# A change to a kernel

A Trainium2 kernel in raw Bass. Each change is traced through the code before it is run; then its result is given, and at the end why.

## The inputs

From the reference program:

~~~python
D_MODEL = 1024
BATCH = 1
SEQ = 256
DEPTH = 2
CHUNK = 64
N_MIXERS = 2
N_LAYERS_A = (DEPTH + N_MIXERS - 1) // N_MIXERS
N_LAYERS_B = DEPTH // N_MIXERS
CONV_A_WIDTH = 31
CONV_B_WIDTH = 3
N_GROUPS = 4
EXPERTS_PER_GROUP = 8
N_EXPERTS = N_GROUPS * EXPERTS_PER_GROUP
TOP_K = 2
D_EXPERT = D_MODEL // 2
ROUTE_BLOCK = 128
ALPHA = (2.0 * DEPTH) ** 0.25
BETA = (8.0 * DEPTH) ** -0.25
LN_EPS = 1e-5
HEAD_DIM = 64
ROPE_THETA = 10000.0
A_HEADS = 8
A_CONFIGS = ((128, 1), (512, 4), (2048, 16))
B_HEADS = 8
B_KV_HEADS = 2
B_WINDOW = 128
C_HEADS = 8
IDX_HEADS = 8
IDX_DIM = 64
TOPK_MAX = 256
QUERY_BLOCK = 128
BAND_BLOCK = 128
D_FF = 2816
DN_ALPHA = (2 * DEPTH) ** 0.25
DN_BETA = (8 * DEPTH) ** -0.25
A_W = A_HEADS * HEAD_DIM
B_QW = B_HEADS * HEAD_DIM
B_KW = B_KV_HEADS * HEAD_DIM
C_W = C_HEADS * HEAD_DIM
D_IN = sum(IN_SIZES)
_drawn_inputs = setup_inputs
def setup_inputs(seed=0):
    out = dict(first_inputs(seed))
    for name, value in second_inputs(seed + 1).items():
        if name != "x":
            out[name + "_2"] = value
    return out
def setup_inputs(seed=0):
    import zlib
    import numpy as np
    out = dict(_drawn_inputs(seed))
    spreads = {}
    factors = {'a_b_in': 6.142,
     'a_b_dw': 4.054,
     'a_ln_g': 15.743,
     'a_ln_b': 15.8,
     'a_b_out': 8.837,
     'r_b_group': 11.284,
     'r_b_expert': 7.376,
     'sink_b_2': 23.839,
     'mix_ln_b': 2.694,
     'ffn_ln_g': 2.783,
     'ffn_ln_b': 2.968}
    for name, (base, spread) in spreads.items():
        noise = np.random.default_rng([zlib.crc32(name.encode()), seed]).standard_normal(out[name].shape)
        drawn = base * np.exp(spread * noise) if base else spread * noise
        out[name] = __import__('jax').numpy.asarray(drawn.astype(out[name].dtype))
    for name, factor in factors.items():
        out[name] = (out[name] * factor).astype(out[name].dtype)
    return out
~~~

## The kernel

This version passes the check below. Parts that the changes do not touch are left out, as marked.

~~~python
from contextlib import ExitStack
import numpy as np
import concourse.bass as bass
from concourse import mybir
F32 = mybir.dt.float32
F32R = mybir.dt.float32r
U32 = mybir.dt.uint32
I32 = mybir.dt.int32
ALU = mybir.AluOpType
ACT = mybir.ActivationFunctionType
AX = mybir.AxisListType.X
P = 128
T = 256
D = 1024
KC = 8
E = 32
F = 512
DFF = 2816
DEPTH = 2
ALPHA = (2.0 * DEPTH) ** 0.25
EPS = 1e-5
NEG = -1e30
GONE = -3e38
CW = 31
SLOT = 2048
NSLOT = 6
AREA = 14080
UNITS = 3
AHEAD = 2
C_ID, C_PERM, C_MA, C_MB, C_MC, C_IO, C_IG, C_INV, C_TRI, C_I5 = 0, 128, 256, 640, 1024, 1408, 1440, 1472, 1473, 1601
NCONST = 2113
CAP = 64
TWO_PI = 2.0 * np.pi
def split_const(value, parts, bits):
    out, rest = [], float(value)
    for _ in range(parts - 1):
        e = np.floor(np.log2(abs(rest))) + 1
        q = 2.0 ** (e - bits)
        c = np.floor(rest / q) * q
        out.append(float(c))
        rest -= c
    return out + [float(np.float32(rest))]
def constants():
# ... lines 44 to 64 left out
    c[:, C_INV] = np.tile(inv.astype(np.float32), 4)
# ... lines 66 to 68 left out
class Queue:
    def __init__(self, sem):
        self.sem, self.n, self.ops, self.seen = sem, 0, [], {}
    def wait(self, *tokens):
        for tok in tokens:
            if tok is None:
                continue
            if isinstance(tok, list):
                self.wait(*tok)
                continue
            sem, v = tok
            if self.seen.get(id(sem), 0) < v:
                self.seen[id(sem)] = v
                self.ops.append(lambda e, sem=sem, v=v: e.wait_ge(sem, v))
    def do(self, fn, *waits, mark=True):
        self.wait(*waits)
        if not mark:
            self.ops.append(fn)
            return None
        self.n += 1
        self.ops.append(lambda e, fn=fn: fn(e).then_inc(self.sem, 1))
        return (self.sem, self.n)
    def dma(self, out, in_, sem, *waits):
        self.wait(*waits)
        self.ops.append(lambda e: e.dma_start(out, in_).then_inc(sem[0], 16))
        sem[1] += 16
        return (sem[0], sem[1])
    def emit(self, e):
        for op in self.ops:
            op(e)
# ... lines 99 to 101 left out
        def keep(name, make):
            if name not in kept:
                kept[name] = ctx.enter_context(make())
            return kept[name]
# ... lines 106 to 112 left out
def script(nc, I, out, keep, order, keep_fences, learning):
    if True:
        sb = lambda name, shape, dt=F32: keep(name, lambda: nc.sbuf_tensor(name, shape, dt))
        sem = lambda name: keep("sem_" + name, lambda: nc.semaphore(name))
        dsem = lambda name: [sem(name), 0]
        PE, V, S, G, SP = (Queue(sem(n)) for n in ("pe", "ve", "ac", "po", "sy"))
# ... lines 119 to 141 left out
        YB = [keep(f"y{i}", lambda i=i: nc.psum_tensor(f"y{i}", [P, 512], F32)) for i in range(4)]
        WB = [keep(f"w{i}", lambda i=i: nc.psum_tensor(f"w{i}", [P, 512], F32)) for i in range(4)]
        y_read = [None] * 4
        w_read = [None] * 4
        w_next = [0]
        def bank():
            i = w_next[0] % 4
            w_next[0] += 1
            PE.wait(w_read[i])
            return i, WB[i]
        def area(off, *shape):
            n = int(np.prod(shape))
            assert off + n <= AREA, (off, shape)
            a = arena[:, off:off + n]
            if len(shape) == 1:
                return a
            names = "abcd"[:len(shape)]
            return a.rearrange(f"p ({' '.join(names)}) -> p {' '.join(names)}",
                               **{k: s for k, s in zip(names, shape)})
# ... lines 161 to 176 left out
        def block(src, k, n):
            view = lambda r: r[:, 0:k * n].rearrange("p (k n) -> p k n", k=k)
            i, r, tok = piece((view, src.rearrange("(k p) n -> p k n", p=P)))
            return i, view(r), tok
# ... lines 181 to 187 left out
        def make_unit(i):
# ... lines 189 to 207 left out
            unit_made.append((flat(0), flat(1), tl, s))
        def unit(key, src, k, n, cut, shape, last):
            if learning:
                order.append((key, src, k, n, cut, shape, last))
            i = unit_at[0]
            unit_at[0] += 1
            assert order[i][0] == key
            stop = min([f for f in fences if f > i] + [len(order)])
            while len(unit_made) < min(i + 1 + AHEAD, stop):
                make_unit(len(unit_made))
            wh, wl, tok, s = unit_made[i]
            PE.wait(tok)
            return wh, wl, s
        def done(s, tok):
            unit_pe[s] = tok
        def mm(o, l, r, start, stop, mark=False, **kw):
            return PE.do(lambda e: e.matmul(o, l, r, start=start, stop=stop, **kw), mark=mark)
        def tr(o, i, idn, mark=False):
            return PE.do(lambda e: e.transpose(o, i, idn), mark=mark)
# ... lines 227 to 234 left out
        def put(tile, at, name, ap, n):
            rows[name] = tile * P + at
            return (G if tile else SP).dma(vrows[at:at + n, tile, :], ap, s_v[tile])
# ... lines 238 to 283 left out
        wi, b = bank()
        tk = tr(b[:, 0:nv[0]], vrows[0:nv[0], 0, :], const[0:nv[0], 0:nv[0]], mark=True)
        t_col0 = V.do(lambda e, b=b: e.tensor_copy(cols[:, 0, 0:nv[0]], b[:, 0:nv[0]]), tk)
        w_read[wi] = t_col0
        def other_cols():
            wi, b = bank()
            PE.wait(t1, t2, t3, t4)
            for j in range(1, 5):
                tk = tr(b[:, (j - 1) * P:(j - 1) * P + nv[j]], vrows[0:nv[j], j, :], const[0:nv[j], 0:nv[j]], mark=(j == 4))
            for j in range(1, 5):
                tv = V.do(lambda e, j=j: e.tensor_copy(cols[:, j, 0:nv[j]], b[:, (j - 1) * P:(j - 1) * P + nv[j]]), tk)
            w_read[wi] = tv
# ... lines 296 to 298 left out
        def dw(j, f):
            r = j * 8 + f
            return cols[:, 3 + r // 124, r % 124:r % 124 + 1]
# ... lines 302 to 342 left out
        def ada_steps(n):
            while n and jobs:
                n -= 1
                try:
                    next(jobs[0])
                except StopIteration:
                    jobs.pop(0)
        def ada_inputs():
            for g in range(4):
                src = I["ada_b"][1:2, :].rearrange("o (c g n) -> o g c n", c=3, g=4)[:, g, :, :]
                t_ab[0] = S.dma(bias[32 * g:32 * g + 32, 1, :, :], src.to_broadcast([32, 3, 512]), s_ab,
                                *[(q.sem, q.n) for q in (PE, V, S, G)])
            t_ca[0] = V.do(lambda e: e.tensor_copy(cact, ca.unsqueeze(2).to_broadcast([P, KC, 32])),
                           *[(q.sem, q.n) for q in (PE, V, S, G)])
        def spread(l, which, *waits):
            PE.wait(mod_done[("row", l, which)])
            for h in range(2):
                wi, b = bank()
                p = 64 * which + 32 * h
                tk = mm(b[:, :], ones[p:p + 1, :], grow[p:p + 1, l, :], True, True, mark=True)
                tv = V.do(lambda e, b=b, h=h: e.tensor_scalar(gb[:, h * 512:(h + 1) * 512], b[:, :], 1.0, None, ALU.add), tk)
                w_read[wi] = tv
            return tv
        SHM, SCM, GM, SHF, SCF, GF = range(6)
        mvec = lambda l, w: mcol[:, l, 8 * w:8 * w + 8]
        def fold(gcol, bcol, l, sc, sh, *waits):
            if sc is None:
                V.do(lambda e: e.tensor_copy(ab[:, 0, :], gcol), *waits)
                return V.do(lambda e: e.tensor_copy(ab[:, 1, :], bcol))
            t = V.do(lambda e: e.tensor_scalar(ab[:, 2, :], mvec(l, sc), 1.0, None, ALU.add), *waits)
            if gcol is None:
                V.do(lambda e: e.tensor_copy(ab[:, 0, :], ab[:, 2, :]), t)
                return V.do(lambda e: e.tensor_copy(ab[:, 1, :], mvec(l, sh)))
            V.do(lambda e: e.tensor_tensor(ab[:, 0, :], ab[:, 2, :], gcol, ALU.mult), t)
            t = V.do(lambda e: e.tensor_tensor(ab[:, 3, :], ab[:, 2, :], bcol, ALU.mult))
            return V.do(lambda e: e.tensor_tensor(ab[:, 1, :], ab[:, 3, :], mvec(l, sh), ALU.add), t)
        ht_rd = [None, None]
        def to_feature(src, t_src, t_ab, t_free):
            toks = []
            for f in range(0, KC, 2):
# ... lines 383 to 404 left out
                Q = V if u else G
# ... lines 406 to 418 left out
        def load_ln(gsrc, bsrc, last=False):
            def load():
                SP.dma(lnp[:, 0, :], gsrc.to_broadcast([P, D]), s_ln, lnp_free[0])
                t_ln[0] = SP.dma(lnp[:, 1, :], bsrc.to_broadcast([P, D]), s_ln)
                if not last:
                    t_ln[0] = S.do(lambda e: e.activation(lnp[:, :, :], lnp[:, :, :], ACT.Copy, scale=ALPHA), t_ln[0])
            ln_plan[:] = [len(released) + NSLOT + 3, load]
        def layer_norm(t_y, gate):
# ... lines 427 to 450 left out
            def rest():
                for t in range(2):
                    tg = G.do(lambda e, t=t: e.tensor_tensor(xa[:, t, :], vv[:, t, :], lnp[:, 0, :], ALU.mult), tx[t], t_ln[0])
                    tg = G.do(lambda e, t=t: e.tensor_tensor(xa[:, t, :], xa[:, t, :], lnp[:, 1, :], ALU.add), tg)
                lnp_free[0] = tg
                xa_tok[0] = tg
            return tx, rest
        def proj(dst, u, t_h):
            wh, wl, s_ = u
            for kc in range(KC):
                PE.wait(t_h[kc])
                for i, (a, z) in enumerate(((wh, hh), (wh, hl), (wl, hh))):
                    tk = mm(dst, a[:, kc * P:(kc + 1) * P], z[:, kc, :], kc == 0 and i == 0, kc == KC - 1 and i == 2,
                            mark=(kc == KC - 1 and i == 2))
            done(s_, tk)
            return tk
        def cunit(name, src, c0, q, n=256):
            return unit((name, c0), src[:, c0:c0 + n], KC, n, lambda w: w[:, :, q * P:(q + 1) * P], (KC, P),
                        q == n // P - 1)
# ... lines 470 to 483 left out
        def out_rows(name, src, t_z, started=False):
            for k in range(KC):
                j, q = divmod(k, 2)
                u = unit((name, j), src[256 * j:256 * j + 256, :], 2, D, lambda w, q=q: w[:, q, :], (D,), q == 1)
                ty = rows_unit(k, KC, u, hh[:, k, :], hl[:, k, :], t_z[k], started)
            return ty
        def split(hi, lo, src, *waits):
            th = S.do(lambda e: e.copy(hi, src), *waits)
            return [th, G.do(lambda e: e.tensor_tensor(lo, src, hi.bitcast(F32), ALU.subtract), th)]
        t_rope, t_sink = [], []
# ... lines 494 to 511 left out
        def mixer_a(t_h):
# ... lines 513 to 523 left out
            def tap(Q, j, f):
# ... lines 525 to 534 left out
                elif j == 0:
                    t_acc[f] = Q.do(lambda e: e.tensor_scalar(acc[:, f, :], uT[:, f, 0:T], dw(0, f), col("a_b_dw", f),
                                                              ALU.mult, ALU.add), tu[f], tz)
                else:
                    t_acc[f] = Q.do(lambda e: e.scalar_tensor_tensor(acc[:, f, :], uT[:, f, j:j + T], dw(j, f),
                                                                     acc[:, f, :], ALU.mult, ALU.add), t_acc[f])
            def conv(Q, *fs):
                beside[Q is V][0].extend([lambda j=j, f=f: tap(Q, j, f) for j in range(CW) for f in fs])
            for f in range(KC):
                j, q = divmod(f, 2)
                wi, b = bank()
                proj(b[:, 0:T], cunit("a_in", I["a_w_in"][0], 256 * j, q), t_h)
                tk = proj(b[:, T:2 * T], cunit("a_in", I["a_w_in"][0], D + 256 * j, q), t_h)
                r = f % 4
                ts = S.do(lambda e, b=b, f=f, r=r: e.activation(tmp[:, r, :], b[:, T:2 * T], ACT.Sigmoid,
                                                                bias=col("a_b_in", 8 + f)), tk, tmp_rd[r])
                tv = V.do(lambda e, b=b, f=f, r=r: e.scalar_tensor_tensor(
                    uT[:, f, 30:30 + T], b[:, 0:T], col("a_b_in", f), tmp[:, r, :], ALU.add, ALU.mult), ts, tk)
                w_read[wi] = tv
                tmp_rd[r] = tv
                tu.append(tv)
                if f == 0:
                    rotary_tables()
# ... lines 558 to 562 left out
            for todo, _ in beside:
                while todo:
                    todo.pop(0)()
            t_free = tk
            ada_steps(16)
            low_by[0] = V
            wi, b = bank()
            PE.wait(*t_acc, t_ones)
            for f in range(KC):
                tk = mm(b[:, 0:T], ones[:, :], acc[:, f, :], f == 0, f == KC - 1, mark=(f == KC - 1))
            td, tq = [], []
            for f in range(KC):
                td.append(V.do(lambda e, f=f, b=b: e.scalar_tensor_tensor(acc[:, f, :], b[:, 0:T], -1.0 / D, acc[:, f, :],
                                                                     ALU.mult, ALU.add), tk))
                tq.append(S.do(lambda e, f=f: e.activation(sq[:, f, :], acc[:, f, :], ACT.Square), td[-1], prod_rd[f]))
            w_read[wi] = td[-1]
            wi, b = bank()
            for f in range(KC):
                PE.wait(tq[f])
# ... lines 582 to 588 left out
            tg = G.do(lambda e: e.tensor_tensor(rsd, var, nhalf.to_broadcast([P, 2]), ALU.pow), tv, t_nh)
            wi, b = bank()
            PE.wait(tg)
            for t in range(2):
# ... lines 593 to 596 left out
            for f in range(KC):
                tv = V.do(lambda e, f=f: e.tensor_tensor(acc[:, f, :], acc[:, f, :], tmp[:, 1, :], ALU.mult), tg)
                ts = S.do(lambda e, f=f: e.activation(sq[:, f, :], acc[:, f, :], ACT.Silu, bias=col("a_ln_b", f),
                                                      scale=col("a_ln_g", f)), tv, tk)
                tzs.append(split(hh[:, f, :], hl[:, f, :], sq[:, f, :], ts, t_free))
            for t in range(2):
                for h in range(2):
# ... lines 604 to 606 left out
        def mixer_b(t_h):
# ... lines 608 to 615 left out
            for f in range(KC):
                j, q = divmod(f, 2)
                wi, b = bank()
                proj(b[:, 0:T], cunit("b_in", src, D + 256 * j, q), t_h)
                tk = proj(b[:, T:2 * T], cunit("b_in", src, 2 * D + 256 * j, q), t_h)
                r = f % 4
                ta = S.do(lambda e, b=b, r=r: e.copy(tmp[:, r, :], b[:, 0:T]), tk, tmp_rd[r])
                tv = V.do(lambda e, b=b, f=f, r=r: e.tensor_tensor(uT[:, f, 2:2 + T], b[:, T:2 * T], tmp[:, r, :], ALU.mult), ta)
                w_read[wi] = tv
                tmp_rd[r] = tv
                wi, b = bank()
                tk = proj(b[:, 0:T], cunit("b_in", src, 256 * j, q), t_h)
                ta = S.do(lambda e, b=b, f=f: e.copy(gbT[:, f, :], b[:, 0:T]), tk)
                w_read[wi] = ta
                w = lambda i, f=f: col("b_w_dw", i * 8 + f)
                tv = V.do(lambda e, f=f, w=w: e.tensor_scalar(zT[:, f, :], uT[:, f, 0:T], w(0), None, ALU.mult), tv, tz)
                for i in (1, 2):
                    tv = V.do(lambda e, f=f, w=w, i=i: e.scalar_tensor_tensor(
                        zT[:, f, :], uT[:, f, i:i + T], w(i), zT[:, f, :], ALU.mult, ALU.add), tv)
                tzf.append(V.do(lambda e, f=f: e.tensor_tensor(zT[:, f, :], zT[:, f, :], gbT[:, f, :], ALU.mult), tv, ta))
                ada_steps(1)
            ada_steps(8)
            tzs = [split(hh[:, f, :], hl[:, f, :], zT[:, f, :], tzf[f], tk) for f in range(KC)]
            return out_rows("b_out", I["b_w_out"][0], tzs)
        def moe(l, t_h):
# ... lines 641 to 665 left out
            twr = V.do(lambda e: e.tensor_tensor(wrl, wr[:, l, :, :], wrh.bitcast(F32), ALU.subtract), th)
            wi, b = bank()
            PE.wait(t_m, t_ones, twr, *t_h)
            for t in range(2):
# ... lines 670 to 679 left out
            for t in range(2):
                v(lambda e, t=t: e.max(m8[:, t, 0, :], lg[:, t, 0:8]))
                v(lambda e, t=t: e.max_index(ix[:, t, 0, :], m8[:, t, 0, :], lg[:, t, 0:8]))
                tv = v(lambda e, t=t: e.tensor_scalar(sc[:, t, 0:1], m8[:, t, 0, 0:1], -1.0, None, ALU.mult))
# ... lines 684 to 688 left out
                v(lambda e, t=t: e.tensor_tensor(lg[:, t, 8:40], lg[:, t, 8:40], pen[:, t, :], ALU.add))
                v(lambda e, t=t: e.max(m8[:, t, 1, :], lg[:, t, 8:40]))
                v(lambda e, t=t: e.max_index(ix[:, t, 1, :], m8[:, t, 1, :], lg[:, t, 8:40]))
                tv = v(lambda e, t=t: e.tensor_scalar(sc[:, t, 0:1], m8[:, t, 1, 0:1], -1.0, None, ALU.mult), ts)
# ... lines 693 to 701 left out
                to_ = v(lambda e, t=t: e.tensor_tensor(oo[:, t, :], oh[:, t, 0, :], oh[:, t, 1, :], ALU.add))
            wi, b = bank()
            PE.wait(to_)
            tri = const[:, C_TRI:C_TRI + P]
# ... lines 706 to 713 left out
            for r in range(3):
                v(lambda e, r=r: e.tensor_scalar(blk_n[:, 1 + 32 * r:33 + 32 * r], cnt[:, :], float(CAP * (r + 1)), None,
                                                 ALU.is_gt))
            v(lambda e: e.tensor_reduce(most, cnt[:, :], AX, ALU.max))
            t_blk = v(lambda e: e.tensor_scalar(blk_n[:, 0:1], most, float(CAP), None, ALU.is_gt))
            for t in range(2):
# ... lines 720 to 723 left out
            v(lambda e: e.scalar_tensor_tensor(slot, sc[:, :, 0:2], float(CAP), rk.rearrange("p (t j) -> p t j", t=2),
                                               ALU.mult, ALU.add) if False else
              e.scalar_tensor_tensor(slot.rearrange("p (t j) -> p t j", t=2), sc[:, :, 0:2], float(CAP),
                                     rk.rearrange("p (t j) -> p t j", t=2), ALU.mult, ALU.add))
# ... lines 728 to 756 left out
            def gather(g, kc):
                u = g % 2
                wi, b = bank()
                PE.wait(t_S[g])
                for t in range(2):
# ... lines 762 to 764 left out
                if kc % 2:
                    tv = V.do(lambda e, b=b: e.tensor_scalar(xg[:, u, kc, :], b[:, :], ab[:, 0, kc:kc + 1],
                                                             ab[:, 1, kc:kc + 1], ALU.mult, ALU.add), tk, x_done.get(g - 2))
                else:
                    tv = S.do(lambda e, b=b: e.activation(xg[:, u, kc, :], b[:, :], ACT.Identity, bias=ab[:, 1, kc:kc + 1],
                                                          scale=ab[:, 0, kc:kc + 1]), tk, x_done.get(g - 2))
                w_read[wi] = tv
                t_xg.setdefault(g, []).append(tv)
            x_done = {}
            hd_t, he_t, ye_t, ct_t = {}, {}, {}, {}
            hd_rd, he_rd, ye_rd, ct_rd = [None] * 2, [None] * 2, [None] * 2, [None] * 2
            def up(e_):
                g, u, x0 = e_ // 8, (e_ // 8) % 2, CAP * (e_ % 8)
                wi, b = bank()
                PE.wait(*t_xg[g])
                for h in range(4):
# ... lines 781 to 798 left out
            def turn(e_):
                i = e_ % 2
                wi, b = bank()
                PE.wait(hd_t[e_])
                for c in range(2):
# ... lines 804 to 807 left out
                if e_ % 2 == 0:
                    g, u, x0 = e_ // 8, (e_ // 8) % 2, CAP * (e_ % 8)
                    i = (e_ // 2) % 2
                    wi, b = bank()
                    PE.wait(t_C[g])
                    for t in range(2):
                        tk = tr(b[:, t * P:(t + 1) * P], Cg[:, u, t, x0:x0 + P], ident, mark=(t == 1))
                    if e_ % 8 == 6:
                        c_rd[u] = tk
                    ct_t[e_ // 2] = S.do(lambda e, b=b, i=i: e.copy(ct[:, i, :], b[:, 0:T]), tk, ct_rd[i])
                    w_read[wi] = ct_t[e_ // 2]
            def down(e_):
                i = e_ % 2
                wi, b = bank()
                PE.wait(he_t[e_])
                for h in range(2):
# ... lines 824 to 833 left out
                for dh in range(2):
                    Q, nm = (S, "copy") if e_ % 2 else (V, "tensor_copy")
                    o = ye[p0:p0 + 64, pr, dh, :]
                    src = b[64 * dh:64 * dh + 64, :]
                    if e_ % 2:
                        tv = S.do(lambda e, o=o, src=src: e.copy(o, src), tk, ye_rd[pr])
                    else:
                        tv = V.do(lambda e, o=o, src=src: e.tensor_copy(o, src), tk, ye_rd[pr])
                w_read[wi] = tv
# ... lines 843 to 876 left out
            for i in range(UNITS):
                unit_pe[i] = tk[1]
            fences.append(len(order)) if learning else None
            return tk
        def late(l, t_blk, Sg, Cg, xg, hd, he, ye, ct, sc):
# ... lines 882 to 890 left out
            def loads(e):
                x = at[id(e)]
                n = 0
                for h in range(4):
                    dst = ring[:, h, :].rearrange("p (k u n) -> p k u n", k=2, u=2)
                    for q, nm in enumerate(("e_w_gate", "e_w_up")):
                        src = I[nm][l].rearrange("e (h k p) n -> p h e k n", h=4, p=P)[:, h, bass.ds(x, 1), :, :]
                        e.dma_start(dst[:, :, q, :], src[:, 0, :, :]).then_inc(late_dma, 16)
                for h in range(2):
                    dst = ring[:, 4 + h, :].rearrange("p (k n) -> p k n", k=2)
                    src = I["e_w_down"][l].rearrange("e (h k p) n -> p h e k n", h=2, p=P)[:, h, bass.ds(x, 1), :, :]
                    e.dma_start(dst, src[:, 0, :, :]).then_inc(late_dma, 16)
            t_w = (late_dma, 160)
            for t in range(2):
# ... lines 905 to 955 left out
            def walk(q, who, body):
                def run(e):
                    e.wait_ge(*t_blk)
                    any_ = e.value_load(blk_n[0:1, 0:1], min_val=0, max_val=1)
                    with e.If(any_ != 0):
                        for tok in before:
                            e.wait_ge(*tok)
                        with e.Fori(0, 3) as r:
                            with e.Fori(0, E) as x:
# ... lines 965 to 970 left out
                                with e.If(here != 0):
                                    at[id(e)] = x
                                    body(e)
                                    if who is None:
# ... lines 975 to 977 left out
                                        for s_ in late_go:
                                            e.sem_inc(s_, 1)
                                    else:
                                        e.drain().then_inc(late_in, 1)
                                        e.wait_ge(late_go[who], 1)
                                        e.sem_clear(late_go[who])
                q.ops.append(run)
            walk(SP, None, loads)
            walk(PE, 0, pe.emit)
# ... lines 987 to 989 left out
        def ffn(name, win, wout, t_h):
# ... lines 991 to 993 left out
            def down(k):
                j, q = divmod(k, 2)
                r = k % 4
                u = unit((name, "o", j), wout[256 * j:256 * j + 256, :], 2, D, lambda w, q=q: w[:, q, :], (D,), q == 1)
                ty = rows_unit(k, 22, u, zsp[:, r, 0, :], zsp[:, r, 1, :], th[k])
                zrd[r] = ty[1]
                return ty
            for k in range(22):
                j, q = divmod(k, 2)
                wi, b = bank()
                proj(b[:, 0:T], cunit(name, win, 256 * j, q), t_h)
                tk = proj(b[:, T:2 * T], cunit(name, win, DFF + 256 * j, q), t_h)
# ... lines 1006 to 1014 left out
        def hybrid(l, t_h):
            W = I["w_in_2"][l]
            o = 0
            def take(*shape):
                nonlocal o
                a = area(o, *shape)
                o += int(np.prod(shape))
                return a
# ... lines 1023 to 1027 left out
            gates = [take(KC, T), take(KC, T)]
            sm = take(4, 384)
            isc = take(384)
            pt = take(2, 384)
            maskc = take(384)
            stt = take(2, 2, 4)
            mT = vv[:, :, :].rearrange("p a (b t) -> p (a b) t", t=T)
            oh = zsp[:, :, 0, :]
            ol = zsp[:, :, 1, :]
            raw_rd, rot_rd = [None] * 2, [None] * 2
            cnt_ = [0]
            def rope(src, dst, scale, tk, wi, *waits):
                r = cnt_[0] % 2
                cnt_[0] += 1
                ta = S.do(lambda e, r=r: e.activation(raw[:, r, :], src, ACT.Copy, scale=scale), tk, raw_rd[r])
                w_read[wi] = ta
                wj, b = bank()
                PE.wait(ta)
                tp = mm(b[:, 0:T], perm, raw[:, r, :], True, True, mark=True)
                tg = G.do(lambda e, r=r: e.tensor_tensor(rot[:, r, :], raw[:, r, :], cos[:, :], ALU.mult), ta, t_rope, rot_rd[r])
                raw_rd[r] = [tg, tp]
                tv = V.do(lambda e, b=b: e.tensor_tensor(dst, b[:, 0:T], sin[:, :], ALU.mult), tp, t_rope, *waits)
                w_read[wj] = tv
                tv = V.do(lambda e, r=r: e.tensor_tensor(dst, dst, rot[:, r, :], ALU.add), tv, tg)
                rot_rd[r] = tv
                return tv
            pend = []
            def flush():
                for f in pend:
                    f()
                pend.clear()
            tok_of = {}
            def later(key, b, dst, scale, tk, wi, *waits):
                flush()
                pend.append(lambda: tok_of.__setitem__(key, rope(b[:, 0:T], dst, scale, tk, wi, *waits)))
            def feat_chunk(c0, f, dst, key, scale, *waits):
                j, q = divmod(f, 2)
                wi, b = bank()
                tk = proj(b[:, 0:T], cunit(("w", l), W, c0 + 256 * j, q), t_h)
                later(key, b, dst[:, f, :], scale, tk, wi, *waits)
            def dup(piece_, c0, dst, key, last, *waits):
                u = unit(*piece_, lambda w: w[:, :, c0:c0 + 64].unsqueeze(2).to_broadcast([P, KC, 2, 64]), (KC, 2, 64), last)
                wi, b = bank()
                tk = proj(b[:, 0:T], u, t_h)
                later(key, b, dst, 1.0, tk, wi, *waits)
            def tokmajor(piece_, c0, n, dst, last, *waits):
                u = unit(*piece_, lambda w: w[:, :, c0:c0 + n], (KC, n), last)
                wi, b = bank()
                for t in range(2):
                    for kc in range(KC):
                        PE.wait(t_h[kc])
                        for i, (a, z) in enumerate(((hh, u[0]), (hl, u[0]), (hh, u[1]))):
                            tk = mm(b[:, t * T:t * T + n], a[:, kc, t * P:(t + 1) * P], z[:, kc * n:kc * n + n],
                                    kc == 0 and i == 0, kc == KC - 1 and i == 2, mark=(kc == KC - 1 and i == 2))
                done(u[2], tk)
                flush()
                tv = V.do(lambda e, b=b: e.tensor_copy(dst, b[:, :].rearrange("p (t n) -> p t n", t=2)[:, :, 0:n]), tk, *waits)
                w_read[wi] = tv
                return tv
            g_tok = {}
            g_rd = [None, None]
            def gate(bi, f):
                j, q = divmod(f, 2)
                wi, b = bank()
                tk = proj(b[:, 0:T], cunit(("w", l), W, 3528 + D * bi + 256 * j, q), t_h)
                flush()
                g = gates[bi % 2][:, f, :]
                g_tok[(bi, f)] = S.do(lambda e, b=b, g=g: e.activation(g, b[:, 0:T], ACT.Sigmoid), tk, g_rd[bi % 2])
                w_read[wi] = g_tok[(bi, f)]
                return tk
            m_tok = [None] * KC
            SEG = ((0, 128), (128, 384))
            def ipiece():
                return ("wi", l), W[:, 3456:3528], KC, 72
            def cpiece():
                return ("wc", l), W[:, 2816:2944], KC, 128
            def bpiece():
                return ("wb", l), W[:, 2048:2304], KC, 256
            for f in range(4):
                feat_chunk(2944, f, qB, "qi", 1.0)
            dup(ipiece(), 0, kB[:, 0, :], "ki", False)
            t_wi = tokmajor(ipiece(), 64, 8, wi_[:, :, :], True)
            for f in range(4):
                feat_chunk(2304, f, qA, "qc", 0.125)
            srd = [None] * 4
            tacc = None
            def index_head(h):
                nonlocal tacc
                p = 64 * (h % 2)
                wi, b = bank()
                PE.wait(tok_of["qi"], tok_of["ki"])
                q = qB[p:p + 64, h // 2, :]
                k = kB[p:p + 64, 0, :]
                mm(b[:, 0:128], q[:, 0:128], k[:, 0:128], True, True)
                tk = mm(b[:, 128:384], q[:, 128:256], k[:, 0:256], True, True, mark=True)
                r = h % 2
                ts = S.do(lambda e, b=b, r=r: e.activation(sm[:, r, :], b[:, 0:384], ACT.Relu), tk, srd[r])
                w_read[wi] = ts
                for t, (a, z) in enumerate(SEG):
                    if h == 0:
                        tv = V.do(lambda e, t=t, a=a, z=z, r=r: e.tensor_scalar(
                            isc[:, a:z], sm[:, r, a:z], wi_[:, t, h:h + 1], None, ALU.mult), ts, t_wi)
                    else:
                        tv = V.do(lambda e, t=t, a=a, z=z, r=r: e.scalar_tensor_tensor(
                            isc[:, a:z], sm[:, r, a:z], wi_[:, t, h:h + 1], isc[:, a:z], ALU.mult, ALU.add), ts, tacc)
                tacc = tv
                srd[r] = tv
                return tk
            flush()
            for h in range(8):
                t_idx = index_head(h)
            dup(cpiece(), 0, kA[:, 0, :], "kc", False)
            t_vc = tokmajor(cpiece(), 64, 64, vc[:, :, :], True)
            flush()
            tv = V.do(lambda e: e.tensor_tensor(isc, isc, const[:, C_MC:C_MC + 384], ALU.add), tacc)
            top = small[:, 128:144].rearrange("p (t k) -> p t k", t=2)
            last = [tv, tv]
            def top_round():
                for t, (a, z) in enumerate(SEG):
                    last[t] = V.do(lambda e, t=t, a=a, z=z: e.max(top[:, t, :], isc[:, a:z]), last[t])
                for t, (a, z) in enumerate(SEG):
                    last[t] = V.do(lambda e, t=t, a=a, z=z: e.match_replace(isc[:, a:z], top[:, t, :], isc[:, a:z], GONE),
                                   last[t])
            for f in range(8):
                gate(2, f)
                top_round()
            tv = V.do(lambda e: e.tensor_scalar(maskc, isc, -2e38, NEG, ALU.is_gt, ALU.mult), last[1])
            t_mc = V.do(lambda e: e.tensor_tensor(maskc, maskc, const[:, C_MC:C_MC + 384], ALU.add), tv)
            pt_rd = [None] * 2
            o_rd = [None] * 4
            def heads(qq, kk, mask, t_mask, vsl, t_v, t_qk, fill, sinks=None):
                t_o, state, per = [], {}, -(-len(fill) // 8)
                def filler():
                    for _ in range(per):
                        if fill:
                            fill.pop(0)()
                def scores(j):
                    flush()
                    u = j % 2
                    tkk, banks = [], []
                    for q in range(2):
                        p = 64 * q
                        wi, b = bank()
                        PE.wait(*t_qk())
                        a_, b_ = qq[p:p + 64, j, :], kk(j)[p:p + 64, :]
                        mm(b[:, 0:128], a_[:, 0:128], b_[:, 0:128], True, True)
                        tkk.append(mm(b[:, 128:384], a_[:, 128:256], b_[:, 0:256], True, True, mark=True))
                        banks.append((wi, b))
                    mx, dn = stt[:, u, 0, :], stt[:, u, 1, :]
                    for q in range(2):
                        wi, b = banks[q]
                        for t, (a, z) in enumerate(SEG):
                            tv = V.do(lambda e, a=a, z=z, r=2 * u + q, i=2 * q + t, b=b: e.tensor_tensor_reduce(
                                sm[:, r, a:z], b[:, a:z], mask[:, a:z], 1.0, GONE, ALU.add, ALU.max,
                                mx[:, i:i + 1]), tkk[q], t_mask, srd[2 * u + q])
                        w_read[wi] = tv
                    nmx = small[:, 160 + 4 * u:164 + 4 * u]
                    if sinks is not None:
                        sk = sinks(j)
                        tv = V.do(lambda e: e.tensor_tensor(mx, mx, sk, ALU.max), tv, t_sink)
                    tv = V.do(lambda e: e.tensor_scalar(nmx, mx, -1.0, None, ALU.mult), tv)
                    for q in range(2):
                        for t, (a, z) in enumerate(SEG):
                            ts = S.do(lambda e, a=a, z=z, r=2 * u + q, i=2 * q + t: e.activation(
                                sm[:, r, a:z], sm[:, r, a:z], ACT.Exp, bias=nmx[:, i:i + 1], accum_out=dn[:, i:i + 1]), tv)
                    if sinks is not None:
                        t4 = small[:, 176 + 4 * u:180 + 4 * u]
                        tv = V.do(lambda e: e.tensor_tensor(t4, nmx, sk, ALU.add), tv)
                        te = S.do(lambda e: e.activation(t4, t4, ACT.Exp), tv)
                        ts = V.do(lambda e: e.tensor_tensor(dn, dn, t4, ALU.add), te, ts)
                    rd = small[:, 192 + 4 * u:196 + 4 * u]
                    tv = V.do(lambda e: e.reciprocal(rd, dn), ts)
                    tn = []
                    for q in range(2):
                        for t, (a, z) in enumerate(SEG):
                            tg = G.do(lambda e, a=a, z=z, r=2 * u + q, i=2 * q + t: e.tensor_scalar(
                                sm[:, r, a:z], sm[:, r, a:z], rd[:, i:i + 1], None, ALU.mult), tv)
                        tn.append(tg)
                    state[j] = tn
                def finish(j):
                    flush()
                    u, tn = j % 2, state[j]
                    wo, bo = bank()
                    for q in range(2):
                        wi, b = bank()
                        PE.wait(tn[q])
                        r = 2 * u + q
                        tr(b[:, 0:128], sm[:, r, 0:128], ident)
                        tr(b[:, 128:256], sm[:, r, 128:256], ident)
                        tk = tr(b[:, 256:384], sm[:, r, 256:384], ident, mark=True)
                        srd[r] = tk
                        tc = S.do(lambda e, q=q, b=b: e.copy(pt[:, q, :], b[:, 0:384]), tk, pt_rd[q])
                        w_read[wi] = tc
                        PE.wait(tc, t_v)
                        h = 2 * j + q
                        mm(bo[64 * q:64 * q + 64, 0:256], vsl(h, 0), pt[:, q, 0:256], True, False)
                        tk = mm(bo[64 * q:64 * q + 64, 128:256], vsl(h, 1), pt[:, q, 256:384], False, True, mark=True)
                        pt_rd[q] = tk
                    th = V.do(lambda e, j=j: e.tensor_copy(oh[:, j, :], bo[:, 0:256]), tk, o_rd[j])
                    tl = V.do(lambda e, j=j: e.tensor_tensor(ol[:, j, :], bo[:, 0:256], oh[:, j, :].bitcast(F32), ALU.subtract), th)
                    w_read[wo] = tl
                    t_o.append(tl)
                scores(0)
                for j in range(4):
                    filler()
                    if j < 3:
                        scores(j + 1)
                    filler()
                    finish(j)
                while fill:
                    fill.pop(0)()
                return t_o
            def branch(nm, bi, t_o):
                def two(nh, hf):
                    u = unit(("br", nm, l, nh), I[f"w_br_{nm}_2"][l, :, 512 * nh:512 * nh + 512], 4, 512,
                             lambda w: w[:, :, 256 * hf:256 * hf + 256], (4, 256), hf == 1)
                    wi, b = bank()
                    for c in range(2):
                        for k in range(4):
                            PE.wait(t_o[k])
                            for i, (a, z) in enumerate(((u[0], oh), (u[0], ol), (u[1], oh))):
                                tk = mm(b[:, T * c:T * c + T], a[:, k * 256 + c * P:k * 256 + c * P + P], z[:, k, :],
                                        k == 0 and i == 0, k == 3 and i == 2, mark=(k == 3 and i == 2))
                    done(u[2], tk)
                    flush()
                    for j in range(4):
                        o_rd[j] = tk
                    for c in range(2):
                        f = 4 * nh + 2 * hf + c
                        g = gates[bi % 2][:, f, :]
                        bb = b[:, T * c:T * c + T]
                        if m_tok[f] is None:
                            m_tok[f] = V.do(lambda e, g=g, f=f, bb=bb: e.tensor_tensor(mT[:, f, :], bb, g, ALU.mult),
                                            tk, g_tok[(bi, f)], xa_tok[0])
                            g_rd[bi % 2] = m_tok[f]
                            w_read[wi] = m_tok[f]
                        else:
                            tv = V.do(lambda e, g=g, bb=bb: e.tensor_tensor(g, bb, g, ALU.mult), tk, g_tok[(bi, f)])
                            w_read[wi] = tv
                            m_tok[f] = G.do(lambda e, g=g, f=f: e.tensor_tensor(mT[:, f, :], mT[:, f, :], g, ALU.add),
                                            tv, m_tok[f])
                            g_rd[bi % 2] = m_tok[f]
                return [lambda nh=nh, hf=hf: two(nh, hf) for nh in range(2) for hf in range(2)]
            def vbk():
                t_v["b"] = tokmajor(bpiece(), 128, 128, vb[:, :, :], True)
                flush()
            def vak(j):
                piece_ = ("wv", l, j), W[:, 1024 + 256 * j:1280 + 256 * j], KC, 256
                tokmajor(piece_, 0, 128, va[:, :, 256 * j:256 * j + 128], False)
                t_v["a"] = tokmajor(piece_, 128, 128, va[:, :, 256 * j + 128:256 * j + 256], True)
            t_v = {}
            fill = [lambda f=f: feat_chunk(1536, f, qB, "qb", 0.125, t_idx) for f in range(4)]
            fill += [lambda: dup(bpiece(), 0, kB[:, 0, :], "kb0", False, t_idx),
                     lambda: dup(bpiece(), 64, kB[:, 1, :], "kb1", False), vbk]
            fill += [lambda f=f: gate(1, f) for f in range(8)]
            t_oc = heads(qA, lambda j: kA[:, 0, :], maskc, t_mc, lambda h, s_: vc[:, s_, :], t_vc,
                         lambda: (tok_of["qc"], tok_of["kc"]), fill)
            free_a = (PE.sem, PE.n)
            fill = branch("c", 2, t_oc)
            fill += [lambda f=f: feat_chunk(0, f, qA, "qa", 0.125, free_a) for f in range(4)]
            fill += [lambda f=f: feat_chunk(512, f, kA, "ka", 1.0, free_a) for f in range(4)]
            fill += [lambda: vak(0), lambda: (vak(1), flush())]
            fill += [lambda f=f: gate(0, f) for f in range(8)]
            sk = lambda j: sink[:, l, 2 * j:2 * j + 2, :].rearrange("p h t -> p (h t)")
            rest_b = fill[14:]
            t_ob = heads(qB, lambda j: kB[:, j // 2, :], const[:, C_MB:C_MB + 384], t_const,
                         lambda h, s_: vb[:, s_, 64 * (h // 4):64 * (h // 4) + 64], t_v["b"],
                         lambda: (tok_of["qb"], tok_of["kb0"], tok_of["kb1"]), fill[:14], sk)
            t_oa = heads(qA, lambda j: kA[:, j, :], const[:, C_MA:C_MA + 384], t_const,
                         lambda h, s_: va[:, s_, 64 * h:64 * h + 64], t_v["a"],
                         lambda: (tok_of["qa"], tok_of["ka"]), branch("b", 1, t_ob) + rest_b)
            for f in branch("a", 0, t_oa):
                f()
            t_free = (PE.sem, PE.n)
            tz = [split(hh[:, f, :], hl[:, f, :], mT[:, f, :], m_tok[f], t_free) for f in range(KC)]
            return out_rows(("w_out", l), I["w_out_2"][l], tz)
        jobs.append(ada(0, 0))
        ada_steps(8)
        other_cols()
        tf = fold(None, None, 0, SCM, SHM, mod_done[(0, 0)])
        t_h = to_feature(xa, [t_x, t_x], tf, None)
        xa_tok[0] = S.do(lambda e: e.activation(xa[:, :, :], xa[:, :, :], ACT.Copy, scale=ALPHA), (PE.sem, PE.n))
        for l in range(DEPTH):
            load_ln(I["mix_ln_g"][l:l + 1, :], I["mix_ln_b"][l:l + 1, :])
            ty = mixer_a(t_h) if l == 0 else mixer_b(t_h)
            tg = spread(l, 0)
            tx, rest = layer_norm(ty, tg)
            if l == 0:
                jobs.append(ada(1, 0))
                ada_steps(5)
            tf = fold(colr("mix_ln_g", 8 * l, 8), colr("mix_ln_b", 8 * l, 8), l, SCF, SHF, *t_h)
            t_h = to_feature(vv, tx, tf, ty[1])
            ada_steps(8)
            rest()
            tg = spread(l, 1)
# ... lines 1323 to 1326 left out
            if l == 0:
# ... lines 1328 to 1330 left out
                tf = fold(g_, b_, 1, SCM, SHM, *t_h)
            else:
                tf = fold(g_, b_, None, None, None, *t_h)
            t_h = to_feature(vv, tx, tf, ty[1])
            ada_steps(3)
            rest()
        for l in range(DEPTH):
            for j in range(3):
# ... lines 1339 to 1342 left out
                elif j == 1:
                    ty = hybrid(l, t_h)
                else:
                    ty = ffn(("f2", l), I["ffn2_in_2"][l], I["ffn2_out_2"][l], t_h)
                tx, rest = layer_norm(ty, 1.0 if j == 1 else 0.5)
                if not last:
                    i = 8 * (3 * l + j)
# ... lines 1350 to 1355 left out
_INS = ["x", "c", "ada_w", "ada_b", "a_w_in", "a_b_in", "a_w_dw", "a_b_dw", "a_ln_g", "a_ln_b", "a_w_out", "a_b_out",
# ... lines 1357 to 1359 left out
def kernel(**inputs):
# ... lines 1361 to 1366 left out
    for name in _INS:
        a = _np.ascontiguousarray(inputs[name])
        arrays[f"in_{name}_dram"] = a
        aps[name] = nc.dram_tensor(f"in_{name}_dram", a.shape, _mybir.dt.from_np(a.dtype), kind="ExternalInput").ap()
    c = constants()
    arrays["in_consts_dram"] = c
    aps["consts"] = nc.dram_tensor("in_consts_dram", c.shape, _mybir.dt.float32, kind="ExternalInput").ap()
    o = nc.dram_tensor("out_0_dram", (1, T, D), _mybir.dt.float32, kind="ExternalOutput").ap()
# ... lines 1375 to 1378 left out
~~~

## The check

Each version is built for the chip and then run in the instruction-level simulator with its race detector on. The run must end, and the outputs must be finite and agree with the reference within bounds. A version can fail by a data race, a semaphore race, a deadlock, NaN or inf, wrong values, a read of memory that it has not written, or a refusal by the build. The simulator fills memory that was never written with NaN and refuses most reads of bytes that still belong to an earlier tile.

## Change 1, to the kernel above

~~~diff
--- before.py
+++ after.py
@@ -1053,13 +1053,13 @@
                 return tv
             pend = []
             def flush():
-                for f in pend:
+                for _, f in pend:
                     f()
                 pend.clear()
             tok_of = {}
             def later(key, b, dst, scale, tk, wi, *waits):
                 flush()
-                pend.append(lambda: tok_of.__setitem__(key, rope(b[:, 0:T], dst, scale, tk, wi, *waits)))
+                pend.append((key, lambda: tok_of.__setitem__(key, rope(b[:, 0:T], dst, scale, tk, wi, *waits))))
             def feat_chunk(c0, f, dst, key, scale, *waits):
                 j, q = divmod(f, 2)
                 wi, b = bank()
@@ -1092,7 +1092,7 @@
                 tk = proj(b[:, 0:T], cunit(("w", l), W, 3528 + D * bi + 256 * j, q), t_h)
                 flush()
                 g = gates[bi % 2][:, f, :]
-                g_tok[(bi, f)] = S.do(lambda e, b=b, g=g: e.activation(g, b[:, 0:T], ACT.Sigmoid), tk, g_rd[bi % 2])
+                g_tok[(bi, f)] = S.do(lambda e, b=b, g=g: e.activation(g, b[:, 0:T], ACT.Tanh, scale=0.5), tk, g_rd[bi % 2])
                 w_read[wi] = g_tok[(bi, f)]
                 return tk
             m_tok = [None] * KC
@@ -1156,23 +1156,25 @@
             pt_rd = [None] * 2
             o_rd = [None] * 4
             def heads(qq, kk, mask, t_mask, vsl, t_v, t_qk, fill, sinks=None):
-                t_o, state, per = [], {}, -(-len(fill) // 8)
+                t_o, state, points = [], {}, [12]
                 def filler():
-                    for _ in range(per):
-                        if fill:
-                            fill.pop(0)()
+                    for _ in range(max(-(-len(fill) // points[0]), 2 if points[0] > 10 else 0)):
+                        fill.pop(0)()
+                    points[0] -= 1
                 def scores(j):
-                    flush()
+                    if any(key in t_qk for key, _ in pend):
+                        flush()
                     u = j % 2
                     tkk, banks = [], []
                     for q in range(2):
                         p = 64 * q
                         wi, b = bank()
-                        PE.wait(*t_qk())
+                        PE.wait(*[tok_of[key] for key in t_qk])
                         a_, b_ = qq[p:p + 64, j, :], kk(j)[p:p + 64, :]
                         mm(b[:, 0:128], a_[:, 0:128], b_[:, 0:128], True, True)
                         tkk.append(mm(b[:, 128:384], a_[:, 128:256], b_[:, 0:256], True, True, mark=True))
                         banks.append((wi, b))
+                    flush()
                     mx, dn = stt[:, u, 0, :], stt[:, u, 1, :]
                     for q in range(2):
                         wi, b = banks[q]
@@ -1201,24 +1203,27 @@
                     for q in range(2):
                         for t, (a, z) in enumerate(SEG):
                             tg = G.do(lambda e, a=a, z=z, r=2 * u + q, i=2 * q + t: e.tensor_scalar(
-                                sm[:, r, a:z], sm[:, r, a:z], rd[:, i:i + 1], None, ALU.mult), tv)
+                                sm[:, r, a:z], sm[:, r, a:z], rd[:, i:i + 1], 0.5, ALU.mult, ALU.mult), tv)
                         tn.append(tg)
                     state[j] = tn
-                def finish(j):
-                    flush()
-                    u, tn = j % 2, state[j]
-                    wo, bo = bank()
+                def turned(j):
+                    tn = state[j]
                     for q in range(2):
                         wi, b = bank()
                         PE.wait(tn[q])
-                        r = 2 * u + q
+                        r = 2 * (j % 2) + q
                         tr(b[:, 0:128], sm[:, r, 0:128], ident)
                         tr(b[:, 128:256], sm[:, r, 128:256], ident)
                         tk = tr(b[:, 256:384], sm[:, r, 256:384], ident, mark=True)
                         srd[r] = tk
-                        tc = S.do(lambda e, q=q, b=b: e.copy(pt[:, q, :], b[:, 0:384]), tk, pt_rd[q])
-                        w_read[wi] = tc
-                        PE.wait(tc, t_v)
+                        tn[q] = S.do(lambda e, q=q, b=b: e.copy(pt[:, q, :], b[:, 0:384]), tk, pt_rd[q])
+                        w_read[wi] = tn[q]
+                    flush()
+                def finish(j):
+                    tn = state[j]
+                    wo, bo = bank()
+                    for q in range(2):
+                        PE.wait(tn[q], t_v)
                         h = 2 * j + q
                         mm(bo[64 * q:64 * q + 64, 0:256], vsl(h, 0), pt[:, q, 0:256], True, False)
                         tk = mm(bo[64 * q:64 * q + 64, 128:256], vsl(h, 1), pt[:, q, 256:384], False, True, mark=True)
@@ -1233,9 +1238,10 @@
                     if j < 3:
                         scores(j + 1)
                     filler()
+                    turned(j)
+                    filler()
                     finish(j)
-                while fill:
-                    fill.pop(0)()
+                flush()
                 return t_o
             def branch(nm, bi, t_o):
                 def two(nh, hf):
@@ -1257,12 +1263,12 @@
                         g = gates[bi % 2][:, f, :]
                         bb = b[:, T * c:T * c + T]
                         if m_tok[f] is None:
-                            m_tok[f] = V.do(lambda e, g=g, f=f, bb=bb: e.tensor_tensor(mT[:, f, :], bb, g, ALU.mult),
+                            m_tok[f] = V.do(lambda e, g=g, f=f, bb=bb: e.scalar_tensor_tensor(mT[:, f, :], g, 1.0, bb, ALU.add, ALU.mult),
                                             tk, g_tok[(bi, f)], xa_tok[0])
                             g_rd[bi % 2] = m_tok[f]
                             w_read[wi] = m_tok[f]
                         else:
-                            tv = V.do(lambda e, g=g, bb=bb: e.tensor_tensor(g, bb, g, ALU.mult), tk, g_tok[(bi, f)])
+                            tv = V.do(lambda e, g=g, bb=bb: e.scalar_tensor_tensor(g, g, 1.0, bb, ALU.add, ALU.mult), tk, g_tok[(bi, f)])
                             w_read[wi] = tv
                             m_tok[f] = G.do(lambda e, g=g, f=f: e.tensor_tensor(mT[:, f, :], mT[:, f, :], g, ALU.add),
                                             tv, m_tok[f])
@@ -1281,7 +1287,7 @@
                      lambda: dup(bpiece(), 64, kB[:, 1, :], "kb1", False), vbk]
             fill += [lambda f=f: gate(1, f) for f in range(8)]
             t_oc = heads(qA, lambda j: kA[:, 0, :], maskc, t_mc, lambda h, s_: vc[:, s_, :], t_vc,
-                         lambda: (tok_of["qc"], tok_of["kc"]), fill)
+                         ("qc", "kc"), fill)
             free_a = (PE.sem, PE.n)
             fill = branch("c", 2, t_oc)
             fill += [lambda f=f: feat_chunk(0, f, qA, "qa", 0.125, free_a) for f in range(4)]
@@ -1292,10 +1298,10 @@
             rest_b = fill[14:]
             t_ob = heads(qB, lambda j: kB[:, j // 2, :], const[:, C_MB:C_MB + 384], t_const,
                          lambda h, s_: vb[:, s_, 64 * (h // 4):64 * (h // 4) + 64], t_v["b"],
-                         lambda: (tok_of["qb"], tok_of["kb0"], tok_of["kb1"]), fill[:14], sk)
+                         ("qb", "kb0", "kb1"), fill[:14], sk)
             t_oa = heads(qA, lambda j: kA[:, j, :], const[:, C_MA:C_MA + 384], t_const,
                          lambda h, s_: va[:, s_, 64 * h:64 * h + 64], t_v["a"],
-                         lambda: (tok_of["qa"], tok_of["ka"]), branch("b", 1, t_ob) + rest_b)
+                         ("qa", "ka"), branch("b", 1, t_ob) + rest_b)
             for f in branch("a", 0, t_oa):
                 f()
             t_free = (PE.sem, PE.n)
~~~

### Trace

1. The diff, in order.
- `pend` entries become `(key, f)`; `flush` unpacks them.
- `gate` writes `Tanh` at scale 0.5 into `gates`, reading one of the four `WB` banks.
- `filler` gets a 12-point schedule. The flush in `scores` moves behind its matmuls unless a needed key is pending.
- The Pool scaling of `sm` gains a factor 0.5.
- `finish` splits into `turned` (transposes, copies to `pt`) and `finish` (products into `bo`), with a filler between. The `while fill` drain becomes a flush.
- `branch` uses `scalar_tensor_tensor` with `g`, 1.0, `bb`.
- The three `heads` calls pass key tuples.

2. Arithmetic. Sigmoid(x) is 0.5·(1 + tanh(x/2)). The gate now holds tanh(x/2), the branch forms `(g + 1) * bb`, and the missing 0.5 sits in the probabilities, since `sm` is multiplied by `rd` and then 0.5. All three branches pass through `heads`, and all gates through `gate`. `oh` and `ol` are halved exactly, and the branch products are linear in them. The sink path changes `mx` and `dn`, before the reciprocal. Values agree.

3. Operands. The Pool `tensor_scalar` reads SBUF `sm` with a `[P,1]` scalar and an immediate, and touches no PSUM. The Vector operation has one tensor input in PSUM (`bb`) and one in SBUF (`g`), which respects the Trainium skill's limit in "PSUM — Partial Sum Buffer" of one PSUM tensor input. `Tanh` is a listed activation with immediate scale. In-place `g` runs at equal indices. Legal.

4. Does every filler get popped, and never from an empty list? There are three fillers for each of four j, twelve in all.
- First call, 15 entries: 2, 2, ceil(11/10) = 2, ceil(9/9) = 1, then 8 gates at 8 points, one each. Total 15.
- Second, 14: 2, 2, then ten singles.
- Third, 4 + 8 = 12: 2, 2, then eight singles, two empty points.
The forced 2 only applies at points 12 and 11, with at least 10 entries left. `fill[14:]` of 22 entries is the eight `gate(0)` calls. The drain is not needed.

5. Do later `two` calls read `oh` after the next `heads` overwrites it? `finish(0)` writes `oh[:, 0, :]` after `o_rd[0]`, which covers only calls already traced. In calls two and three the four `two` functions go at points 12 and 11, both before `turned(0)`. The last sets `o_rd[j] = tk` for all j. Closed by the 2 at `points[0] > 10`.

6. Is a bank reused while its reader is only pending? `later` leaves `w_read[wi]` stale until `rope` runs. The first call, counting from `scores(0)` on banks 0, 1:
- Point 12: qb0 bank 2; qb1 bank 3, flushing qb0, whose rope takes bank 0. Pending: 3.
- `scores(1)`: banks 1, 2; then flush: `w_read[3] = ta`, and `bank()` returns 3 behind that token. The score readers of 1 and 2 are recorded afterwards, before another allocation.
- Point 11: qb2 bank 0; qb3 bank 1, rope of qb2 bank 2. Pending: 1.
- `turned(0)`: banks 3, 0, each reader recorded at once; flush: rope bank 1 behind `ta`.
- Point 10: kb0 bank 2; kb1 bank 3, rope of kb0 bank 0. Pending: 3.
- `finish(0)`: bank 1, recorded by `tl`. Point 9, `vbk`: bank 2, rope of kb1 bank 3 behind its own read.
No stale wait is used.

7. The second call is the longer deferral. At point 10 qa0 takes bank b; `finish(0)` b+1; at point 9 qa1 takes b+2 and qa0's rope b+3. With qa1 pending, `scores(2)` takes b and b+1, both recorded, and the flush reuses b+2 after `ta`. Point 8: qa2 on b+3; `turned(1)` takes b, b+1; rope b+2. Point 7: qa3 b+3; `finish(1)` b; point 6: ka0 b+1, rope of qa3 b+2. Points 5 to 3 repeat it (ka1 before `scores(3)`, ka2 before `turned(2)`, ka3 before `finish(2)`), then `vak(0)` flushes. Never do four allocations cover a pending bank before its read token exists.

8. Do scores read an unwritten or stale q or k? `t_qk` tests pending keys first. Before the first call an explicit `flush()` has run and "qc", "kc" are set. In calls two and three the keys were completed by the preceding call, which ends with `flush()`. "qa" written during call two goes into `qA`, while the scores read `qB` and `kB`. Its write waits for `free_a`, a PE count taken after all first-call matmuls. The last token of each key is a Vector token, above those of earlier chunks. Closed.

9. `sm`, `pt` and `state`. `turned(j)` waits on Pool's token, transposes, sets `srd[r]`, and replaces `tn[q]` by the copy's token; `finish(j)` waits on that and `t_v`. `scores(2)` comes after `turned(0)`, so its `srd` entries are current. `turned(1)` comes after `finish(0)`, so `pt_rd` names the product's completion. `rd` at u is rewritten at j+2 only behind reductions that waited for transposes, which waited for Pool's reads. The earlier filler touches neither `pt` nor `sm`.

10. PSUM accumulation in `bo`: for each q, a start matmul over columns 0:256, then an accumulating one on 128:256, back to back on partitions 64q. The two q lie in different quadrants; by the skill's page on PSUM, the second start clears only its own quadrants' bits. The filler runs outside this pair.

11. Gates. `gate(0)` overwrites `gates[0]` in call three; branch c, its reader, was traced in call two, so `g_rd[0]` holds its last Vector token. Branch b's Pool additions read `gates[1]`, which nothing rewrites in this layer. `mT` is first written by branch c, because all of c precedes b.

12. Deadlock and the stream of weights. All waits name tokens already traced, so a moved flush position adds no cycle. The units keep their old relative order, as the fill lists are unchanged and `heads` takes no units itself. The bodies of `make_unit` and `piece` are partly left out, but their sequence of requests is the same.

13. Weighing. No fault was found. The riskiest access is the rope matmul issued by the flush behind the score matmuls, which reuses the pending bank itself; `w_read[wi] = ta` ahead of `wj, b = bank()` closes it. The second risk, overwriting `oh`, is closed by the forced pops. The forecast is a pass.

Verdict before the run: it passes the check (chance of passing: 91 in 100).

### Result

The version passed the check.

## Why change 1 passed

A near version failed with a data race:

~~~text
PsumBankConflict: PSUM bank conflict (core 0): Activation READ(w0) and the earlier PE WRITE(w0) both use PSUM bank 4, partitions 0-31, and nothing orders them: the earlier instruction is PE instruction #5604 and engine Activation is only synchronized with PE instructions through #5588.
Prior Instruction I-8949 :  PE Matmult out=[dt.float32@w0_set:[[512, 128], [1, 256]]] in=[dt.float32r@hh_set+1280:[[2048, 128], [1, 256]], dt.float32r@wsp_set+4736:[[6144, 128], [1, 128]]] start_tensor_calc=False stop_tensor_calc=False tile_size=(128, 128) tile_position=(0, 0) 
[cut]
~~~

From that version to this one:

~~~diff
--- before.py
+++ after.py
@@ -1159,5 +1159,5 @@
                 t_o, state, points = [], {}, [12]
                 def filler():
-                    for _ in range(-(-len(fill) // points[0])):
+                    for _ in range(max(-(-len(fill) // points[0]), 2 if points[0] > 10 else 0)):
                         fill.pop(0)()
                     points[0] -= 1
@@ -1219,4 +1219,5 @@
                         tn[q] = S.do(lambda e, q=q, b=b: e.copy(pt[:, q, :], b[:, 0:384]), tk, pt_rd[q])
                         w_read[wi] = tn[q]
+                    flush()
                 def finish(j):
                     tn = state[j]
~~~

The weakest place is a projection whose rope is still in `pend`. `w_read[wi] = ta` runs only inside `rope`, so until a flush the bank carries its old token, and the fourth later `bank()` hands it out again. The code decides this rule.

In the first `heads` call, counting from `scores(0)` on banks 0 and 1, qb3 takes bank 1 and the rope of qb2 takes 2. `turned(0)` takes 3 and 0. The `flush()` at the end of `turned` then runs the rope of qb3: its Activation copy is queued, `w_read[1]` is set, and the rope's own `bank()` returns 1 behind that token.

Without that flush the next filler, kb0, gets bank 1 with a stale wait. Its `proj` is queued before `later` flushes, so Activation reads qb3's bank after a newer projection has written it.

The message fits: Activation READ(w0) against a PE write reading `hh_set+1280`, which is kc = 5. Its gap, 5604 − 5588 = 16, would make that write the sixteenth matmul (kc = 5, i = 0) after the last transpose, which the `pt` copy waits for, if the ids count only these instructions. That the pair is kb0 over qb3 is likely; the message does not name it. The absolute bank depends on left-out lines.

On a chip. No chip run of this version is shown, and a pass in the simulator leaves that open.

The trace in hindsight. The forecast was right. Step 6 decided it: it followed bank 1 through `turned(0)` and placed the flush before reuse.

Step 7 is false where it says "ka1 before `scores(3)`, ka2 before `turned(2)`, ka3 before `finish(2)`". At points 6, 5 and 4, ka0 precedes `scores(3)`, ka1 precedes `turned(2)` and ka2 precedes `finish(2)`; ka3 comes at point 3, with only `vak(0)` and its flush following before `turned(3)`. Its conclusion survives the shift.

Step 13 ranks the flush behind the score matmuls first, while the run's failure concerns the one in `turned`, traced in step 6. Step 12 rested on left-out `make_unit` and `piece`; the passing run settles that doubt for the simulator.

To carry over. When a deferred reader records its bank token only on running, count every `bank()` call between the write and the flush, and require the flush before the rotation returns to that bank.
